# Linear attention: DMA load order, private semaphores for the late stores, and the final completion waits

A Trainium2 kernel in Tile, reviewed for correctness before it was run.

## The reference

~~~python
import numpy as np
def setup_inputs():
    batch, heads, seq, dim = 8, 12, 512, 64
    return {
        "Q": np.random.randn(batch, heads, seq, dim).astype(np.float32),
        "K": np.random.randn(batch, heads, seq, dim).astype(np.float32),
        "V": np.random.randn(batch, heads, seq, dim).astype(np.float32),
    }
def reference(Q: np.ndarray, K: np.ndarray, V: np.ndarray) -> np.ndarray:
    Q_feat = np.maximum(0, Q)
    K_feat = np.maximum(0, K)
    KV = np.einsum('bhkd,bhkv->bhdv', K_feat, V)
    K_sum = np.sum(K_feat, axis=2)
    numerator = np.einsum('bhqd,bhdv->bhqv', Q_feat, KV)
    denominator = np.einsum('bhqd,bhd->bhq', Q_feat, K_sum)
    return (numerator / (denominator[:, :, :, None] + 1e-10)).astype(np.float32)
import numpy as _np_drawn
_drawn = setup_inputs
def setup_inputs():
    _np_drawn.random.seed(103631162)
    return _drawn()
~~~

## The kernel before

This version passed the check below.

~~~python
from contextlib import ExitStack
import concourse.bass as bass
import concourse.tile as tile
from concourse import bass_utils, mybir
from concourse._compat import with_exitstack
class Order:
    def __init__(self, nc, sems):
        self.nc, self.sems = nc, sems
        self.engines = {"dve": nc.vector, "act": nc.scalar, "pool": nc.gpsimd, "sp": nc.sync}
        self.count = {}
        self.done = {}
        self.length = {}
        self.known = {}
        self.at = {}
        self.writer, self.readers = {}, {}
        self.signals = {}
    def needs(self, who, reads, writes):
        found = {}
        def add(x, same):
            if x is not None and (x[0] != who or same):
                found[x[0]] = max(found.get(x[0], 0), x[1])
        for k in reads:
            add(self.writer.get(k), True)
        for k in writes:
            add(self.writer.get(k), True)
            for x in self.readers.get(k, ()):
                add(x, False)
        known = self.known.setdefault(who, {})
        return {x: n for x, n in found.items() if known.get(x, 0) < n}
    def learn(self, who, x, n):
        known = self.known.setdefault(who, {})
        for y, m in ((x, n), *self.at[x, n].items()):
            known[y] = max(known.get(y, 0), m)
    def note(self, who, what, reads, writes, sem, step):
        n = self.length[what] = self.length.get(what, 0) + 1
        self.count[sem] = self.count.get(sem, 0) + step
        self.done[what, n] = (sem, self.count[sem])
        self.signals[sem, self.count[sem]] = (what, n)
        self.at[what, n] = dict(self.known.setdefault(who, {}))
        for k in reads:
            self.readers.setdefault(k, []).append((what, n))
        for k in writes:
            self.writer[k], self.readers[k] = (what, n), []
    def op(self, who, make, reads=(), writes=(), sem=None, dma=None):
        engine = self.engines[who]
        waits = []
        if dma:
            writes = [*writes, dma]
        todo = self.needs(who, reads, writes)
        while todo:
            x = max(todo, key=lambda y: sum(self.at[y, todo[y]].get(z, 0) >= m for z, m in todo.items()))
            waits.append(self.done[x, todo[x]])
            self.learn(who, x, todo[x])
            todo = self.needs(who, reads, writes)
        for s, value in waits[:-1]:
            engine.wait_ge(self.sems[s], value)
        made = make(engine)
        if waits:
            s, value = waits[-1]
            made.wait_op(self.sems[s], value, "sem-ge")
        if dma:
            made.then_inc(self.sems[dma], 16)
            self.note(who, dma, reads, writes, dma, 16)
        else:
            made.then_inc(self.sems[sem or who], 1)
            self.note(who, who, reads, writes, sem or who, 1)
    def looped(self, waits, reads, writes):
        for s, value in waits:
            self.learn("pe", *self.signals[s, value])
        left = {x: n for x, n in self.needs("pe", reads, writes).items() if x != "pe"}
        assert not left, left
        self.note("pe", "pe", reads, writes, "pe", 1)
@with_exitstack
def kernel_body(
    ctx: ExitStack,
    tc: tile.TileContext,
    Q: bass.AP,
    K: bass.AP,
    V: bass.AP,
    out: bass.AP,
):
    nc = tc.nc
    B, H, S, D = Q.shape
    assert D == 64
    P = 128
    D1 = D + 1
    D4 = D + 4
    NH = B * H
    R = S * 4 // P
    RQ = S * 8 // P
    U = RQ // 2
    NO = NH // 8
    assert NO * 8 == NH and R == 16 and RQ == 32
    AHEAD = 7
    PAIRS = NO - 3
    NI = AHEAD
    NOUT = AHEAD + 2
    LANES = 10
    fp32 = mybir.dt.float32
    bf16 = mybir.dt.bfloat16
    Act = mybir.ActivationFunctionType
    Alu = mybir.AluOpType
    sb = ctx.enter_context(tc.tile_pool(name="sb", bufs=1))
    psum = ctx.enter_context(tc.tile_pool(name="psum", bufs=1, space=bass.MemoryType.PSUM))
    def view(X, f):
        return X.rearrange("b h s d -> (b h s d)").rearrange("(n p f) -> n p f", p=P, f=f)
    Qr, Kr, Vr, Or = view(Q, RQ * D), view(K, R * D), view(V, R * D), view(out, RQ * D)
    ident = sb.tile([P, P], bf16, name="ident")
    ident32 = sb.tile([P, P], fp32, name="ident32")
    mask = sb.tile([P, 2, 2], fp32, name="mask")
    mask_h = sb.tile([P, 8, 2], fp32, name="mask_h")
    kf = [sb.tile([P, R, 2, D], bf16, name=f"kf{g}") for g in range(2)]
    vo = [sb.tile([P, R, 2, D4], bf16, name=f"vo{g}") for g in range(2)]
    kvf = sb.tile([P, 8 * 2 * D1], bf16, name="kvd")
    kvd = kvf.rearrange("p (h d) -> p h d", h=8)
    q2 = sb.tile([P, U, P], bf16, name="q2")
    qt = sb.tile([P, U, P], bf16, name="qt")
    ot = sb.tile([P, U, 8, 16], fp32, name="ot_sb")
    own = sb.tile([P, U, 8, 2], fp32, name="own")
    den = sb.tile([P, RQ], fp32, name="den")
    rec = sb.tile([P, RQ], fp32, name="rec")
    q_sb = [sb.tile([P, U, P], bf16, name=f"q_sb{i}") for i in range(NI)]
    k_sb = [sb.tile([P, 2, R * D], bf16, name=f"k_sb{i}") for i in range(NI)]
    v_sb = [sb.tile([P, 2, R * D], bf16, name=f"v_sb{i}") for i in range(NI)]
    o_sb = [sb.tile([P, RQ, D], fp32, name=f"o_sb{i}") for i in range(NOUT)]
    ps_kv = psum.tile([P, 2, 256], fp32, name="ps_kv")
    ps_den = psum.tile([P, 2, 256], fp32, name="ps_den")
    ps_qt = [psum.tile([P, U // 2, P], bf16, name=f"ps_qt{j}") for j in range(2)]
    ps_x = [psum.tile([P, 1024], fp32, name=f"ps_x{j}") for j in range(2)]
    names = ["dve", "act", "pool", "pe", "q2", "a0", "d0", "d1", "qt", "ev", "t0", "t1", "n0", "n1"]
    lanes = {"pool": [f"gl{i}" for i in range(LANES)], "sp": [f"sl{i}" for i in range(4)]}
    sems = {n: tc.alloc_semaphore("s_" + n) for n in names + lanes["pool"] + lanes["sp"]}
    turn = {"pool": 0, "sp": 0}
    def lane(who):
        turn[who] += 1
        return lanes[who][(turn[who] - 1) % len(lanes[who])]
    do = Order(nc, sems)
    def kv_src(g):
        if g < 2:
            kv = o_sb[g].rearrange("p (c r) d -> p c r d", c=2)
            return kv[:, 0], ("o", g, 0), kv[:, 1], ("o", g, 1)
        i, j = (g // 2) % NI, g % 2
        r = [x[i][:, j].rearrange("p (r d) -> p r d", d=D) for x in (k_sb, v_sb)]
        return r[0], ("k", i, j), r[1], ("v", i, j)
    def load_q(o):
        do.op("pool", lambda e: e.dma_start(out=q_sb[o % NI].rearrange("p u f -> p (u f)"), in_=Qr[o],
                                            single_packet=True),
              writes=[("q", o % NI)], dma=lane("pool"))
    def load_kv(o):
        i = o % NI
        if o < PAIRS:
            for n, X, t in (("K", Kr, k_sb), ("V", Vr, v_sb)):
                do.op("pool", lambda e: e.dma_start(out=t[i], in_=X[2 * o:2 * o + 2].rearrange("g p f -> p g f"),
                                                    single_packet=True),
                      writes=[(n.lower(), i, 0), (n.lower(), i, 1)], dma=lane("pool"))
            return
        for j in range(2):
            for n, X, t in (("K", Kr, k_sb), ("V", Vr, v_sb)):
                do.op("pool", lambda e: e.dma_start(out=t[i][:, j], in_=X[2 * o + j], single_packet=True),
                      writes=[(n.lower(), i, j)], dma=lane("pool"))
    def load(o):
        load_q(o)
        load_kv(o)
    def prep_k(g, s):
        src, key, _, _ = kv_src(g)
        do.op("dve", lambda e: e.tensor_scalar(kf[g % 2][:, :, s, :], src, scalar1=0.0,
                                               scalar2=mask[:, 0, s:s + 1], op0=Alu.max, op1=Alu.mult),
              reads=[key, "mask"], writes=[("kf", g % 2, s)])
    def prep_v(g, t, who, sem=None):
        _, _, src, key = kv_src(g)
        to = vo[g % 2][:, :, t, 2:D + 2]
        m = mask[:, 1, t:t + 1]
        if who == "act":
            make = lambda e: e.activation(to, src, Act.Copy, scale=m)
        else:
            make = lambda e: e.tensor_scalar(to, src, scalar1=m, scalar2=None, op0=Alu.mult)
        do.op(who, make, reads=[key, "mask"], writes=[("vo", g % 2, t)], sem=sem)
    def copy_q(o):
        do.op("dve", lambda e: e.tensor_copy(q2, q_sb[o % NI]), reads=[("q", o % NI)], writes=["q2"], sem="q2")
    def relu_q(j):
        do.op("act", lambda e: e.activation(qt[:, j * (U // 2):(j + 1) * (U // 2)], ps_qt[j], Act.Relu),
              reads=[("pq", j)], writes=[("qt", j)], sem="qt" if j == 1 else None)
    KVD = [("kvd", s, c) for s in range(2) for c in range(2)]
    def evac_kv():
        for s in range(2):
            for c in range(2):
                do.op("act", lambda e: e.copy(
                    kvd[64 * c:64 * c + 64, s:8:2, c * D1:c * D1 + D1].rearrange("p (g t) d -> p g t d", t=2),
                    ps_kv[64 * s:64 * s + 64, :, 0:2 * (D + 2)].rearrange(
                        "p g (t d) -> p g t d", t=2)[:, :, :, c:c + D1]),
                    reads=[("pk", 0), ("pk", 1)], writes=[("kvd", s, c)], sem="ev" if s + c == 2 else None)
    def copy_ot(j, who):
        to, src = ot[:, :, 4 * j:4 * j + 4], ps_x[j].rearrange("p (h u c) -> p u h c", h=4, u=U)
        do.op(who, lambda e: e.copy(to, src) if who == "act" else e.tensor_copy(to, src),
              reads=[("x", j)], writes=[("ot", j)], sem=f"t{j}")
    def denominators():
        ps = ps_den[:, 0].rearrange("p (u h c) -> p u (h c)", u=U, h=8)
        do.op("dve", lambda e: e.scalar_tensor_tensor(
            own.rearrange("p u h c -> p u (h c)"), ps, 1e-10,
            mask_h.rearrange("p h c -> p (h c)").unsqueeze(1).to_broadcast([P, U, 16]), op0=Alu.add, op1=Alu.mult),
            reads=["pd", "mask_h"], writes=["own"])
        do.op("dve", lambda e: e.tensor_reduce(
            out=den.rearrange("p (u c) -> p u c", c=2), in_=own.rearrange("p u h c -> p u c h"), op=Alu.add,
            axis=mybir.AxisListType.X), reads=["own"], writes=["den"])
        do.op("dve", lambda e: e.reciprocal(rec, den), reads=["den"], writes=["rec"])
    def norm(o, j):
        i = (o + 2) % NOUT
        rs = slice(16 * j, 16 * j + 16)
        do.op("dve", lambda e: e.tensor_tensor(o_sb[i][:, rs], ps_x[j].rearrange("p (r d) -> p r d", d=D),
                                               rec[:, rs].unsqueeze(2).to_broadcast([P, 16, D]), op=Alu.mult),
              reads=[("x", j), "rec"], writes=[("o", i, j)], sem=f"n{j}")
    def store(o, j=None):
        i = (o + 2) % NOUT
        rs = slice(0, RQ) if j is None else slice(16 * j, 16 * j + 16)
        to, src = Or[o].rearrange("p (r d) -> p r d", d=D)[:, rs], o_sb[i][:, rs]
        keys = [("o", i, h) for h in range(2) if j in (None, h)]
        if o + AHEAD + 1 < NO:
            do.op("pool", lambda e: e.dma_start(out=to, in_=src, single_packet=True), reads=keys, dma=lane("pool"))
        else:
            keys.append(("k", (NO - 1) % NI, 0))
            do.op("sp", lambda e: e.dma_start(out=to, in_=src), reads=keys, dma=lane("sp"))
    KF = [[("kf", g, 0), ("kf", g, 1), ("vo", g, 0), ("vo", g, 1), ("vo1", g)] for g in range(2)]
    QT = [("qt", 0), ("qt", 1)]
    OT = [("ot", 0), ("ot", 1)]
    def memset(who, ap, value, key):
        do.op(who, lambda e: e.memset(ap, value), writes=[key] if isinstance(key, (str, tuple)) else key)
    def body():
        for g in range(2):
            for n, X, j in (("k", Kr, 0), ("v", Vr, 1)):
                do.op("sp", lambda e: e.dma_start(
                    out=o_sb[g].rearrange("p (c r) d -> p c (r d)", c=2)[:, j], in_=X[g]),
                    writes=[("o", g, j)], dma=lane("sp"))
        load_q(0)
        memset("pool", ident, 0.0, "ident")
        do.op("pool", lambda e: e.affine_select(out=ident, in_=ident, compare_op=Alu.not_equal, fill=1.0, base=0,
                                                pattern=[[-1, P]], channel_multiplier=1),
              reads=["ident"], writes=["ident"])
        for o in range(1, AHEAD + 1):
            load(o)
            if o == 1:
                setup()
        for o in range(NO + 1):
            step(o)
        nc.gpsimd.drain()
    def setup():
        for h in range(4):
            for s in range(2):
                memset("dve", mask[32 * h:32 * h + 32, 0, s:s + 1], 1.0 if h % 2 == s else 0.0, ("m", h, s))
        for t in range(2):
            memset("dve", mask[:, 1, t:t + 1], 0.0, ("m", 4, t))
        for t in range(2):
            do.op("dve", lambda e: e.memset(mask[64 * t:64 * t + 64, 1, t:t + 1], 1.0), writes=[("m", 4, t), "mask"])
        for g in range(2):
            ones = vo[g][:, :, :, 1:D4 - 1]
            memset("dve", ones[:, :, :, 0:D + 2:D1], 0.0, ("vo1", g))
            for t in range(2):
                memset("dve", ones[64 * t:64 * t + 64, :, t, 0:D + 2:D1], 1.0, ("vo1", g))
        prep_k(0, 0)
        prep_k(0, 1)
        prep_v(0, 0, "dve", "d0")
        prep_v(0, 1, "act", "a0")
        do.op("dve", lambda e: e.tensor_copy(ident32, ident), reads=["ident"], writes=["ident32"])
        for c in range(2):
            do.op("dve", lambda e: e.tensor_reduce(
                out=mask_h[:, :, c], in_=ident32.rearrange("p (h b) -> p h b", h=8), op=Alu.add,
                axis=mybir.AxisListType.X), reads=["ident32"], writes=[("mh", c), "mask_h"])
        do.op("dve", lambda e: e.memset(kvf.bitcast(fp32)[:, 0:4 * D1], 0.0), writes=KVD, sem="n0")
        do.op("dve", lambda e: e.memset(kvf.bitcast(fp32)[:, 4 * D1:], 0.0), writes=KVD, sem="n1")
        copy_q(0)
        prep_k(1, 0)
        prep_k(1, 1)
        prep_v(1, 0, "dve")
        prep_v(1, 1, "dve", "d1")
        for j in range(2):
            nc.scalar.sem_inc(sems[f"t{j}"], 1)
            do.note("act", "act", (), (), f"t{j}", 1)
    def step(i):
        r = i + 1
        more, last, late = i + 1 < NO, i == NO, i == NO - 2
        def first():
            copy_q(i + 1)
            prep_k(2 * i + 2, 0)
            prep_k(2 * i + 2, 1)
            prep_v(2 * i + 2, 0, "dve", "d0")
            prep_k(2 * i + 3, 0)
        def second():
            prep_k(2 * i + 3, 1)
            prep_v(2 * i + 3, 0, "dve")
            prep_v(2 * i + 3, 1, "dve", "d1")
        if not last:
            do.looped([("q2", r)], ["q2", "ident"], [("pq", 0)])
            do.looped([], ["q2", "ident"], [("pq", 1)])
            relu_q(0)
            relu_q(1)
            do.looped([("a0", r), ("d0", r)], KF[0], [("pk", 0)])
            do.looped([("d1", r)], KF[1], [("pk", 1)])
            evac_kv()
            if more and not late:
                prep_v(2 * i + 2, 1, "act", "a0")
                first()
        if i > 0:
            o = i - 1
            do.looped([("t0", r), ("t1", r)], [*OT, "ident32"], [("x", 0)])
            do.looped([], [*OT, "ident32"], [("x", 1)])
            for j in range(2):
                norm(o, j)
                if o == NO - 1:
                    store(o, j)
            if o < NO - 1:
                store(o)
            if o + AHEAD + 1 < NO:
                load(o + AHEAD + 1)
        if not last:
            do.looped([("qt", r), ("ev", r)], [*QT, *KVD], ["pd"])
            denominators()
            for j in range(2):
                do.looped([(f"n{j}", r)], [*QT, *KVD], [("x", j)])
            copy_ot(0, "act")
            copy_ot(1, "act" if more else "dve")
            if late:
                prep_v(2 * i + 2, 1, "act", "a0")
                first()
            if more:
                second()
    def products():
        pe = nc.tensor
        def mm(out_, lhsT, rhs):
            return pe.matmul(out_, lhsT, rhs, start=True, stop=True, skip_group_check=True)
        with pe.Fori(1, NO + 2, 1) as r:
            with pe.If(r < NO + 1):
                pe.wait_ge(sems["q2"], r)
                for u in range(U):
                    x = pe.transpose(ps_qt[u // 8][:, u % 8, :], q2[:, u, :], ident)
                    if u % 8 == 7:
                        x.then_inc(sems["pe"], 1)
                for g in range(2):
                    for s in ("a0", "d0") if g == 0 else ("d1",):
                        pe.wait_ge(sems[s], r)
                    for k in range(R):
                        x = pe.matmul(
                            ps_kv[:, g, 0:2 * (D + 2)].rearrange("p (t d) -> p t d", t=2),
                            kf[g][:, k, :, :].rearrange("p s d -> p (s d)"), vo[g][:, k, :, 1:D4 - 1],
                            start=(k == 0), stop=(k == R - 1), skip_group_check=True)
                    x.then_inc(sems["pe"], 1)
            with pe.If(r > 1):
                pe.wait_ge(sems["t0"], r)
                pe.wait_ge(sems["t1"], r)
                for u in range(U):
                    x = pe.transpose(ps_x[u // 8][:, u % 8 * P:u % 8 * P + P],
                                     ot[:, u].rearrange("p h c -> p (h c)"), ident32)
                    if u % 8 == 7:
                        x.then_inc(sems["pe"], 1)
            with pe.If(r < NO + 1):
                pe.wait_ge(sems["qt"], r)
                pe.wait_ge(sems["ev"], r)
                for u in range(U):
                    x = mm(ps_den[:, 0].rearrange("p (u h) -> p u h", u=U)[:, u], qt[:, u, :],
                           kvd[:, :, 0:2 * D1:2 * D1 - 1])
                x.then_inc(sems["pe"], 1)
                q = qt.rearrange("p u (h c) -> p u h c", h=8)
                for h in range(8):
                    if h % 4 == 0:
                        pe.wait_ge(sems[f"n{h // 4}"], r)
                    x = mm(ps_x[h // 4][:, h % 4 * 256:h % 4 * 256 + 256].rearrange("p (u c) -> p u c", u=U),
                           kvd[:, h, 1:2 * D + 1], q[:, :, h, :])
                    if h % 4 == 3:
                        x.then_inc(sems["pe"], 1)
    with tc.tile_critical(no_gpsimd_drain=True):
        body()
        products()
    with tc.tile_critical(no_gpsimd_drain=True):
        for n in lanes["pool"] + lanes["sp"]:
            nc.sync.wait_ge(sems[n], do.count[n])
_INS = ['Q', 'K', 'V']
_OUTS = [((8, 12, 512, 64), 'float32')]
def kernel(**inputs):
    import numpy as _np
    import concourse.bacc as _bacc
    import concourse.tile as _tile
    from concourse import mybir as _mybir
    from concourse.bass_utils import run_bass_kernel_spmd as _run
    nc = _bacc.Bacc("TRN2", target_bir_lowering=False, num_devices=1)
    arrays, args = {}, []
    for name in _INS:
        a = _np.ascontiguousarray(inputs[name])
        if a.dtype.kind in "iu":
            a = a.astype(_np.int64)
        arrays[f"in_{name}_dram"] = a
        args.append(nc.dram_tensor(f"in_{name}_dram", a.shape, _mybir.dt.from_np(a.dtype), kind="ExternalInput").ap())
    for i, (shape, dtype) in enumerate(_OUTS):
        dt = _mybir.dt.from_np(_np.dtype(dtype))
        args.append(nc.dram_tensor(f"out_{i}_dram", shape, dt, kind="ExternalOutput").ap())
    with _tile.TileContext(nc) as tc:
        kernel_body(tc, *args)
    r = _run(nc, [arrays], core_ids=[0])
    got = tuple(r.results[0][f"out_{i}_dram"] for i in range(len(_OUTS)))
    return got[0]
~~~

## The change

The change fetches K and V before Q for each head group. For the last three groups it places Q between the two K/V halves, so the data needed first arrives sooner. Each store issued from SP gets its own semaphore, so it no longer waits for an earlier DMA on a shared lane. The second critical section is dropped: Pool waits for its own lanes at the end of the first section, and SP waits for the nine late stores directly after it, using a register that holds 16.

~~~diff
--- before.py
+++ after.py
@@ -127,11 +127,12 @@
     ps_den = psum.tile([P, 2, 256], fp32, name="ps_den")
     ps_qt = [psum.tile([P, U // 2, P], bf16, name=f"ps_qt{j}") for j in range(2)]
     ps_x = [psum.tile([P, 1024], fp32, name=f"ps_x{j}") for j in range(2)]
     names = ["dve", "act", "pool", "pe", "q2", "a0", "d0", "d1", "qt", "ev", "t0", "t1", "n0", "n1"]
-    lanes = {"pool": [f"gl{i}" for i in range(LANES)], "sp": [f"sl{i}" for i in range(4)]}
-    sems = {n: tc.alloc_semaphore("s_" + n) for n in names + lanes["pool"] + lanes["sp"]}
-    turn = {"pool": 0, "sp": 0}
+    lanes = {"pool": [f"gl{i}" for i in range(LANES)], "sp": [f"sl{i}" for i in range(4)],
+             "last": [f"el{i}" for i in range(AHEAD + 2)]}
+    sems = {n: tc.alloc_semaphore("s_" + n) for n in names + sum(lanes.values(), [])}
+    turn = {n: 0 for n in lanes}
     def lane(who):
         turn[who] += 1
         return lanes[who][(turn[who] - 1) % len(lanes[who])]
     do = Order(nc, sems)
@@ -145,23 +146,28 @@
     def load_q(o):
         do.op("pool", lambda e: e.dma_start(out=q_sb[o % NI].rearrange("p u f -> p (u f)"), in_=Qr[o],
                                             single_packet=True),
               writes=[("q", o % NI)], dma=lane("pool"))
-    def load_kv(o):
+    def load_kv(o, halves=(0, 1)):
         i = o % NI
         if o < PAIRS:
             for n, X, t in (("K", Kr, k_sb), ("V", Vr, v_sb)):
                 do.op("pool", lambda e: e.dma_start(out=t[i], in_=X[2 * o:2 * o + 2].rearrange("g p f -> p g f"),
                                                     single_packet=True),
                       writes=[(n.lower(), i, 0), (n.lower(), i, 1)], dma=lane("pool"))
             return
-        for j in range(2):
+        for j in halves:
             for n, X, t in (("K", Kr, k_sb), ("V", Vr, v_sb)):
                 do.op("pool", lambda e: e.dma_start(out=t[i][:, j], in_=X[2 * o + j], single_packet=True),
                       writes=[(n.lower(), i, j)], dma=lane("pool"))
     def load(o):
+        if o < PAIRS:
+            load_kv(o)
+            load_q(o)
+            return
+        load_kv(o, (0,))
         load_q(o)
-        load_kv(o)
+        load_kv(o, (1,))
     def prep_k(g, s):
         src, key, _, _ = kv_src(g)
         do.op("dve", lambda e: e.tensor_scalar(kf[g % 2][:, :, s, :], src, scalar1=0.0,
                                                scalar2=mask[:, 0, s:s + 1], op0=Alu.max, op1=Alu.mult),
@@ -217,9 +223,9 @@
         if o + AHEAD + 1 < NO:
             do.op("pool", lambda e: e.dma_start(out=to, in_=src, single_packet=True), reads=keys, dma=lane("pool"))
         else:
             keys.append(("k", (NO - 1) % NI, 0))
-            do.op("sp", lambda e: e.dma_start(out=to, in_=src), reads=keys, dma=lane("sp"))
+            do.op("sp", lambda e: e.dma_start(out=to, in_=src), reads=keys, dma=lane("last"))
     KF = [[("kf", g, 0), ("kf", g, 1), ("vo", g, 0), ("vo", g, 1), ("vo1", g)] for g in range(2)]
     QT = [("qt", 0), ("qt", 1)]
     OT = [("ot", 0), ("ot", 1)]
     def memset(who, ap, value, key):
@@ -241,8 +247,10 @@
                 setup()
         for o in range(NO + 1):
             step(o)
         nc.gpsimd.drain()
+        for n in lanes["pool"]:
+            nc.gpsimd.wait_ge(sems[n], do.count[n])
     def setup():
         for h in range(4):
             for s in range(2):
                 memset("dve", mask[32 * h:32 * h + 32, 0, s:s + 1], 1.0 if h % 2 == s else 0.0, ("m", h, s))
@@ -367,11 +375,15 @@
                         x.then_inc(sems["pe"], 1)
     with tc.tile_critical(no_gpsimd_drain=True):
         body()
         products()
-    with tc.tile_critical(no_gpsimd_drain=True):
-        for n in lanes["pool"] + lanes["sp"]:
-            nc.sync.wait_ge(sems[n], do.count[n])
+    sixteen = nc.sync.to_reg(16)
+    section, move = nc.cur_bb.bb.instructions[-2:]
+    tc.add_manual_dep(move, section.name, mybir.DependencyInfo(mybir.DependencyClass.NoSync,
+                                                               mybir.DependencyReason.DATA))
+    for n in lanes["last"]:
+        assert do.count[n] == 16
+        tc.keep_in_program_order(nc.sync.wait_ge(sems[n], sixteen))
 _INS = ['Q', 'K', 'V']
 _OUTS = [((8, 12, 512, 64), 'float32')]
 def kernel(**inputs):
     import numpy as _np
~~~

## The check

The check is the build for the chip, then a run in the instruction-level simulator with its race detector on. The run must end, and the outputs must be finite and agree with the reference within bounds. The ways it can end:

A. it passes
B. a data race: two accesses to the same memory (SBUF, PSUM or DRAM) that nothing orders, a PSUM bank conflict among them
C. a semaphore race: a wait that different increments can meet, or an increment or clear that is not ordered with a wait and can change what the wait sees
D. deadlock or hang: instructions wait on each other for ever, whether the build finds the cycle, the simulator stops, or the run times out
E. NaN or inf turns up in an output or on the way
F. wrong values: finite, but they differ from the reference by more than the check allows
G. a read of memory that was never written or still holds another tile's data, or an access out of bounds
H. the build refuses the kernel: no space, an operand or instruction that the hardware rules do not allow, or a check of the builder such as low-precision accumulation
I. the chip stops the program with an error

## The review, before the run

**Tail waits, the riskiest part.** The nine `nc.sync.wait_ge(sems[n], sixteen)` now stand outside any critical section. If the scheduler moved one ahead of the section, SP would block before issuing the store that raises that semaphore, and the kernel would hang.

Two things hold them back. `tc.add_manual_dep(move, section.name, ...)` orders the register move after the section. Each wait reads the register that move writes and is also passed to `tc.keep_in_program_order`. A NoSync edge is enough, because the stores and the waits share SP's queue.

The fragile line is `section, move = nc.cur_bb.bb.instructions[-2:]`. It assumes that the section is one instruction in the outer block and that `to_reg(16)` emits exactly one more. Nothing in the kernel asks SP for that register earlier. The `reason` argument is omitted and must be optional. A register operand in `wait_ge` is already used by the PE loop (`pe.wait_ge(sems["q2"], r)`).

**Counts on `last`.** SP stores when `o + 8 >= 12`, so for o = 4..11. Groups 4..10 give one store each and group 11 gives two, nine in total. There are `AHEAD + 2` = 9 lanes, so each has one DMA and `do.count[n] == 16` holds. The full 16 is the point where all data has landed, as the Trainium skill's "DMA: Bandwidth & Descriptors" states. No other increment can meet these waits.

**Lanes `sl0..3`.** They now carry only the four initial loads. The final waits on them are gone, but the `prep_k` and `prep_v` calls for g = 0 and 1 wait for all four at 16. No increment is left unobserved.

**Pool lanes.** There is 1 for Q0, 21 for groups 1..7, 4 stores, 3 for group 8 and 15 for groups 9..11, making 44 DMAs. Over ten lanes that is five on `gl0..3` (80) and four on the others (64). `do.count` holds those totals, and Pool waits for them after issuing everything. Reuse of a lane is still serialised, since `writes = [*writes, dma]` makes the next DMA wait for the previous one.

**Load reorder.**
- Group 7 reuses slot 0. K/V slot 0 has no earlier user, and `load_q(7)` waits for `copy_q(0)`, which `setup()` emitted at o = 1.
- Groups 8..11 reuse slots 1..4. Their K/V and Q readers were emitted in steps 0..3, before the loads of steps 1..4, so `needs` sees every reader.
- The two `halves` calls cover j = 0 and 1 once each. For o < `PAIRS` the early return loads both.
- No cycle forms: Pool waits only on DVE, ACT or DMA work that does not itself need the load being issued.

**Late stores.** Their extra key `("k", 4, 0)` resolves to group 11's first K half, emitted in step 4, while the first SP store is emitted in step 5. That DMA now precedes Q11 on the queue, so the stores may start earlier. Their data is guarded separately by `("o", i, h)`.

**`o_sb` reuse.** Groups 9, 10 and 11 write slots 2, 3 and 4, which stores 0, 1 and 2 read. Those are Pool stores, and DVE is ordered after them before `norm`. No SP store's slot is written again.

**PE.** The `looped` waits and the `pe` increments are unchanged. PE's needs are met by `q2`, `a0`, `d0`, `d1`, `qt`, `ev`, `t*` and `n*`, not by knowledge carried through a DMA lane, so the reorder cannot trip `assert not left`.

**PSUM, shapes, dtypes, numerics.** These are untouched. Casting loads stay on Pool, and SP moves fp32 to fp32. Nine more semaphores, 37 in all, fit within the 256 on the core, of which some are reserved.

Least trust: the manual edge and register move after the section, where failure would be a build refusal or a hang. The numbers and the dependency chain both close.

A 0.72, B 0.02, C 0.05, D 0.07, E 0.01, F 0.02, G 0.01, H 0.09, I 0.01

Forecast: A.

## The result

The version passed the check.

## An earlier try

An earlier version of this change deadlocked:

~~~text
DeadlockException: Deadlock detected!
simulate(): machine quiescent with 49 timeline(s) still parked — deadlock:
  core 0 I-144: parked on SemWait { wait: SyncWait { sync_type: semaphore, id: 124, ant_name: Some("s_sl0"), wait_mode: sem_ge_imm, wait_value: Some(16), wait_reg: None }, receive_overhead_ns: 7 }
  core 0 I-145: parked on DeviceAcquire { device: Engine { engine: DVE, component: WAIT_STAGE }, role: OTHER, parts: DeviceParts { mask: 65535, mode: 0 } }
  core 0 I-146: parked on DeviceAcquire { device: Engine { engine: DVE, component: WAIT_STAGE }, role: OTHER, parts: DeviceParts { mask: 65535, mode: 0 } }
  core 0 I-147: parked on SemWait { wait: SyncWait { sync_type: semaphore, id: 125, ant_name: Some("s_sl1"), wait_mode: sem_ge_imm, wait_value: Some(16), wait_reg: None }, receive_overhead_ns: 4 }
  core 0 I-149: parked on DeviceAcquire { device: Engine { engine: DVE, component: WAIT_STAGE }, role: OTHER, parts: DeviceParts { mask: 65535, mode: 0 } }
  core 0 I-150: parked on DeviceAcquire { device: Engine { engine: DVE, component: WAIT_STAGE }, role: OTHER, parts: DeviceParts { mask: 65535, mode: 0 } }
[cut]
~~~

From that version to this one:

~~~diff
--- before.py
+++ after.py
@@ -377,6 +377,9 @@
         body()
         products()
     sixteen = nc.sync.to_reg(16)
+    section, move = nc.cur_bb.bb.instructions[-2:]
+    tc.add_manual_dep(move, section.name, mybir.DependencyInfo(mybir.DependencyClass.NoSync,
+                                                               mybir.DependencyReason.DATA))
     for n in lanes["last"]:
         assert do.count[n] == 16
         tc.keep_in_program_order(nc.sync.wait_ge(sems[n], sixteen))
~~~

## Which parts matter

Each of these was run through the same check:

- the change without its part at lines 245 to 373 (from `def setup():`) of the kernel before: failed with a semaphore race ("SemaphoreRace: Pool (I-734) clears semaphore 128:s_el0 from 16 to 0 but is not ordered after these increments of it, which may then land after it: /   SP (I-341) (incremented it to 16)")

## Why

**The tail waits against the section.** In code order, SP's four first loads open `body()`, the DVE and ACT readers of `o_sb` follow in `setup()`, SP's nine late stores follow in the steps, and the nine `nc.sync.wait_ge(sems[n], sixteen)` come last, outside the section. Only SP's own stores raise `el0..el8`, so SP must not reach those waits before it has issued the stores.

The earlier try lacked only the three lines that take `section, move` and call `tc.add_manual_dep(move, section.name, ...)`. It deadlocked. I-144 was parked on `s_sl0` at 16 and I-147 on `s_sl1` at 16, and only SP's first loads increment those semaphores. So SP had not delivered even its first work. The reading that fits is that the move and its waits were placed ahead of the section, and SP blocked on an `el` semaphore that it raises itself later. No wait on an `el` semaphore is in the printed part of the log, so this step is inferred.

The earlier try already had `tc.keep_in_program_order` and the register read, so those did not place the waits behind the section. The edge orders `move` after the section, and the waits follow `move`. The slice `nc.cur_bb.bb.instructions[-2:]` depends on `to_reg(16)` adding exactly one instruction directly after the section. The pass agrees with that.

**The late stores' semaphores.** SP stores when `o + AHEAD + 1 < NO` is false, that is for o = 4 to 11. Groups 4 to 10 give seven stores and group 11 gives two, nine in all. `lanes["last"]` has `AHEAD + 2` = 9 entries, so each gets one DMA and `assert do.count[n] == 16` holds. With eight lanes, `el0` would reach 32 and the assert would stop the build (not run).

With the part at lines 245 to 373 left out, both the Pool waits and the new tail go. The old section returns, and it waits on `lanes["pool"] + lanes["sp"]` but not on `lanes["last"]`. That run failed: Pool "clears semaphore 128:s_el0 from 16 to 0 but is not ordered after these increments of it". The message names `el0`; by the code the other eight lanes stand the same way, so the increment on each new lane must be known to have landed before the closing clear, and the nine SP waits supply that.

**The Pool lanes.** Pool waits for its own lanes with `for n in lanes["pool"]: nc.gpsimd.wait_ge(sems[n], do.count[n])`. Pool issues 44 DMAs, numbered 0 to 43 in code order. Store 3 is number 38, the last use of `gl8`. Its `o_sb` slot 5 is not written again, so no later `norm` waits on that last increment. `gl0..3` end at 80 and the others at 64, which are the values in `do.count`. Dropping only this loop was not run.

**Lanes `sl0..3`.** They lost their final waits, but each now carries one load. `prep_k(0, 0)`, `prep_v(0, 0, ...)`, `prep_k(1, 0)` and `prep_v(1, 0, ...)` wait on the four in turn.

**The load order.** `Order.needs` computes waits from keys, so moving `load_q` changes the waits without losing any. All readers of a reused slot are emitted before its reload. The key `("k", (NO - 1) % NI, 0)` is slot 4, last written by group 11's first K half in step 4, and the first SP store comes in step 5.

**Not settled.** No run isolates the load reorder, the need for `keep_in_program_order`, or the reason for a register in place of an immediate 16.

## On a chip

SP's tail waits ask for the full 16 on lanes that each carry one DMA, and Pool's ask for the full total of lanes that hold one DMA in flight at a time; the Trainium skill ("DMA: Bandwidth & Descriptors") says that only the full count means the data has landed, and that completion is not in order per issuing engine, so the tail does not lean on simulated completion order. No chip run is shown, so whether the new load order saves any time stays open.

## The review in hindsight

The forecast was right. The deciding step was: "If the scheduler moved one ahead of the section, SP would block before issuing the store that raises that semaphore, and the kernel would hang." The earlier try deadlocked when the edge was missing. The review closed that path with `tc.add_manual_dep`, and it named the edge and the register move as the place of least trust.

The count of nine stores on nine lanes was also the right work: the assert on 16 rests on it. The run with the tail left out failed on `s_el0`, so these lanes do need waits.

One gap is real but small. The review counted the Pool lanes to 80 and 64 without saying what the waits protect. By its own DMA count, store 3 is the last user of `gl8`, and its `o_sb` slot is not written again, so no later `norm` waits on that increment. The clear at the end of the kernel, which makes an increment a race when the clear is not ordered after it, is not in the printed code.

## What to carry to other kernels

When waits move out of a critical section to the level of the scheduler, find the edge that puts them behind the section. Here `keep_in_program_order` and a shared register were not enough without an explicit edge on the register move. When semaphores are added or split, list every increment and the wait that observes it before the closing clear: an unwaited last store issued from SP is a semaphore race in the detector. Count DMAs per lane from the loop bounds, so that the awaited value is the full total.
